# A change to a kernel

A Trainium2 kernel in raw Bass. Each change is traced through the code before it is run; then its result is given, and at the end why.

## The inputs

From the reference program:

~~~python
D_MODEL = 1024
BATCH = 1
SEQ = 256
DEPTH = 1
SSD_INNER = 2 * D_MODEL
SSD_HEAD_DIM = 64
SSD_HEADS = SSD_INNER // SSD_HEAD_DIM
SSD_GROUPS = 8
SSD_HEADS_PER_GROUP = SSD_HEADS // SSD_GROUPS
SSD_STATE = 128
SSD_CONV = 4
SSD_CHUNK = 128
SSD_CONV_DIM = SSD_INNER + 2 * SSD_GROUPS * SSD_STATE
SC_WIDTH = D_MODEL
SC_KERNEL = 3
N_EXPERTS = 64
TOP_K = 8
N_EXPERT_GROUPS = 8
TOPK_EXPERT_GROUPS = 4
D_EXPERT = 256
ROUTED_SCALE = 2.5
MOE_BLOCK = 128
LN_EPS = 1e-5
RMS_EPS = 1e-5
ALPHA = (2.0 * DEPTH) ** 0.25
BETA = (8.0 * DEPTH) ** -0.25
_IN_SIZES = (SSD_INNER, SSD_CONV_DIM, SSD_HEADS, SC_WIDTH, SC_WIDTH, SC_WIDTH, D_MODEL, D_MODEL)
IN_COLS = int(sum(_IN_SIZES))
IN_SPLITS = [int(v) for v in np.cumsum(_IN_SIZES)[:-1]]
DEPTH_2 = 2
HEAD_DIM = 64
FOX_HEADS = 8
FOX_WIDTH = FOX_HEADS * HEAD_DIM
POOL_GROUPS = 4
POOL_WINDOWS = (2, 4, 8, 16)
POOL_WIDTH = D_MODEL - FOX_WIDTH
POOL_GROUP_DIM = POOL_WIDTH // POOL_GROUPS
Q_BLOCK = 128
DECAY_LORA = 64
def setup_inputs(seed=0):
    out = dict(first_inputs(seed))
    for name, value in second_inputs(seed + 1).items():
        if name != "x":
            out[name + "_2"] = value
    return out
def setup_inputs(seed=0):
    import zlib
    import numpy as np
    out = dict(_drawn_inputs(seed))
    spreads = {}
    factors = {'ssd_conv_b': 8.0,
     'ssd_D': 7.569,
     'ssd_norm_w': 2.861,
     'hy_q_gain_2': 4.024,
     'hy_k_gain_2': 4.089,
     'rw_k_k_2': 6.462,
     'rw_ln_b_2': 6.932}
    for name, (base, spread) in spreads.items():
        noise = np.random.default_rng([zlib.crc32(name.encode()), seed]).standard_normal(out[name].shape)
        drawn = base * np.exp(spread * noise) if base else spread * noise
        out[name] = __import__('jax').numpy.asarray(drawn.astype(out[name].dtype))
    for name, factor in factors.items():
        out[name] = (out[name] * factor).astype(out[name].dtype)
    return out
~~~

## The kernel

This version passes the check below. Parts that the changes do not touch are left out, as marked.

~~~python
from contextlib import ExitStack
import concourse.bass as bass
from concourse import mybir
F32 = mybir.dt.float32
F32R = mybir.dt.float32r
I32 = mybir.dt.int32
ALU = mybir.AluOpType
ACT = mybir.ActivationFunctionType
AX_X = mybir.AxisListType.X
P = 128
T = 256
NT = T // P
D = 1024
KC = D // P
INNER = 2 * D
HEADS = 32
GROUPS = 8
HPG = HEADS // GROUPS
HD = 64
# ... lines 20 to 37 left out
TW = 2048
# ... lines 39 to 53 left out
    at, out = 0, {}
# ... lines 55 to 69 left out
EXPERTS_BEFORE = {"moe": 0, "ffn0": 1, "ffn1": 1 + D_FF // F_E}
EXPERTS_OF = {"moe": 1, "ffn0": D_FF // F_E, "ffn1": D_FF // F_E}
# ... lines 72 to 75 left out
FIRST_UNIT = starts([("solo", 8), ("pair", 16), ("quad", 40), ("over", 40)])
# ... lines 77 to 84 left out
def sets_of(i):
    n = ORDER[:i].count(ORDER[i])
    pair, quad, over = (FIRST_UNIT[name] for name in ("pair", "quad", "over"))
# ... lines 88 to 196 left out
def build(nc, a, out, dbg=None):
    with ExitStack() as ctx:
# ... lines 199 to 208 left out
        twin_r = nc.alloc_sbuf_tensor_at("twin_r", [P, TW], F32R, offset=twin_at)
        spare_at = (nc.sbuf_base + 31) // 32 * 32
        spare = ctx.enter_context(nc.sbuf_tensor("spare", [P, 2, TW], F32))
        high = nc.alloc_sbuf_tensor_at("high", [P, 2, TW], F32R, offset=spare_at)
        cst = ctx.enter_context(nc.sbuf_tensor("cst", [P, N_CONST], F32))
        small = ctx.enter_context(nc.sbuf_tensor("small", [P, 556], F32))
        ps = ctx.enter_context(nc.psum_tensor("ps", [P, BANKS, 512], F32))
        sems = {}
        def sem(name):
            if name not in sems:
                sems[name] = ctx.enter_context(nc.semaphore(name))
            return sems[name]
        def buf(i, n=1):
            return arena[:, i * TW:(i + n) * TW]
        def rbuf(i, n=1):
            return arena_r[:, (i - R_BUFS[0]) * TW:(i - R_BUFS[0] + n) * TW]
# ... lines 225 to 228 left out
        def const(name, n=P):
            return cst[:, CONST[name]:CONST[name] + n]
# ... lines 231 to 238 left out
        def sml(name, n, off=0):
            at = small_at[name] + off
            return small[:, at:at + n]
# ... lines 242 to 252 left out
        def pb(stage, i):
            return ps[:, bank(stage, i), :]
# ... lines 255 to 261 left out
        def full(eng, stage, i):
            eng.wait_ge(sem(f"ps_full{bank(stage, i)}"), use(stage, i) + 1)
# ... lines 264 to 269 left out
        def read(ins, stage, i):
            ins.then_inc(sem(f"ps_read{bank(stage, i)}"), 1)
        def was_read(eng, stage, i):
            eng.wait_ge(sem(f"ps_read{bank(stage, i)}"), use(stage, i) + 1)
# ... lines 274 to 282 left out
        def loaded(pe, stage, i, rounds=0):
# ... lines 284 to 286 left out
        def splits(stage, i, rounds=0):
# ... lines 288 to 294 left out
        class Steps:
            def __init__(self, eng, order):
                self.eng, self.order, self.counts = eng, order, {}
            def __call__(self, ins, name=None):
                name = name or self.order
                self.counts[name] = self.counts.get(name, 0) + 1
                ins.then_inc(sem(name), 1)
                self.eng.wait_ge(sem(name), self.counts[name])
            def read(self, ins, stage, i):
                ins.then_inc(sem(f"ps_read{bank(stage, i)}"), 1)
                self.eng.wait_ge(sem(f"ps_read{bank(stage, i)}"), use(stage, i) + 1)
# ... lines 306 to 327 left out
        b14, b15 = buf(14), buf(15)
# ... lines 329 to 349 left out
        rt_scores, biased, picked, gsel, part_no, unit = (pairs_of(b14[:, 128 * i:128 * (i + 1)]) for i in range(6))
# ... lines 351 to 389 left out
        y_high, y_low = (w.rearrange("p (s n) -> p s n", s=2) for w in (rbuf(3), last_r[:, 1, :]))
# ... lines 391 to 399 left out
        hid = buf(5)[:, 0:512].rearrange("p (t n) -> p t n", t=NT)
        sg = buf(5)[:, 512:1024].rearrange("p (t n) -> p t n", t=NT)
        hidT_hi, hidT_lo = (rbuf(5)[:, o:o + 512].rearrange("p (t n) -> p t n", t=NT) for o in (1024, 1536))
        hT_hi, hT_lo = feat(rbuf(4)), feat(rbuf(13))
        y_hi, y_lo = feat(rbuf(9, 2)), feat(rbuf(7, 2))
        scv_hi, scv_lo = feat(rbuf(5)), feat(rbuf(11))
# ... lines 406 to 412 stand in the diff
        def hi_of(stage, i):
            if stage in ("rw_r", "rw_k", "rw_v"):
                n = TILES[stage] + i - TILES["rw_r"]
                return own_hi["rw_r"][n] if n < 5 else [high[:, 0, :], twin_r[:, :], high[:, 1, :]][(n - 5) % 3]
            if stage in own_hi:
                return own_hi[stage][i]
            return w_hi[slot(stage, i)] if stage in ("ffn0", "ffn1") else high3[(TILES[stage] + i) % 3]
        a0_whole = feat(buf(10))
# ... lines 421 to 430 left out
        pool_w = b15[:, 256:768].rearrange("p (g n) -> p g n", g=4)
        rows2 = b15[:, 64:200]
        shifted = feat(buf(13))
        mixed_r, mixed_k, mixed_w, mixed_a, mixed_v, mixed_g = (feat(buf(i)) for i in (6, 7, 10, 11, 6, 5))
        wide_hi, wide_lo = {"rw_r": rbuf(11), "rw_k": rbuf(12), "rw_v": rbuf(7)}, {"rw_r": rbuf(6), "rw_k": rbuf(7), "rw_v": rbuf(6)}
        ka_row, rk_row = buf(10)[:, 0:D], buf(10)[:, D:2 * D]
        lora1 = buf(0, 2)[:, 0:KC * 288].rearrange("p (k n) -> p k n", n=288)
# ... lines 438 to 458 left out
        def p2(name, n, off=0):
            return sml("p2", n, P2[name] + off)
# ... lines 461 to 465 left out
        def _(sp):
# ... lines 467 to 487 left out
            for s in (3, 4, 5):
                sp.wait_ge(sem(f"w_used{s}"), (TILES["hy_in"] - 1 - s) // SLOTS + 1)
# ... lines 490 to 492 left out
            for s in (1, 2):
                sp.wait_ge(sem(f"w_used{s}"), (TILES["hy_in"] - 1 - s) // SLOTS + 1)
# ... lines 495 to 534 left out
        def _(pool):
# ... lines 536 to 543 left out
            pool.dma_start(b15[:, 616:1128], a["router_w"]).then_inc(sem("params1_in"), 16)
            row(rows1, a["rows1"]).then_inc(sem("params1_in"), 16)
            pool.dma_start(sml("p2", 100), a["p2_params"]).then_inc(sem("params1_in"), 16)
# ... lines 547 to 607 left out
            row(buf(0), a["ln2"]).then_inc(sem("ln_in"), 16)
            pool.wait_ge(sem("combined"), STEPS)
            pool.dma_start(b15[:, 768:1024], a["f_w"]).then_inc(sem("hy_params_in"), 16)
            row(b15[:, 64:200], a["rows2"]).then_inc(sem("hy_params_in"), 16)
            pool.dma_start(b15[:, 256:768], a["pool_w"]).then_inc(sem("hy_params_in"), 16)
            pool.dma_start(b14, a["bands"]).then_inc(sem("hy_params_in"), 16)
            all_read(pool, "hy_out", 4)
            pool.dma_start(buf(0, 2)[:, 0:KC * 288], a["lora1"]).then_inc(sem("lora_in"), 16)
            pool.dma_start(buf(1)[:, 512:512 + D], a["lora2"]).then_inc(sem("lora_in"), 16)
            pool.dma_start(b14[:, D:2 * D], a["g2"][0:P, :]).then_inc(sem("lora_in"), 16)
            pool.dma_start(b15[0:32, D:2 * D], a["g2"][P:160, :]).then_inc(sem("lora_in"), 16)
            row(b15[:, 0:D], a["rw_kk_ka"][:, 0:D]).then_inc(sem("kk_in"), 16)
# ... lines 620 to 637 left out
            pool_step(pool.tensor_tensor(heads(buf(11)), heads(buf(10)), spread(sml("dec", 32), HD), ALU.mult))
# ... lines 639 to 646 left out
            rest_of_tiles("rw_o", 4)
        @block.tensor
        def _(pe):
# ... lines 650 to 657 left out
            def busy_in(stage, unit, count):
                claim(pe, stage, unit)
                busy(pb(stage, unit), count)
# ... lines 661 to 694 left out
            def half_of_unit(stage, lhs, t, u, half, ready=None, quarter_ready=None):
                if half == 0:
                    claim(pe, stage, 2 * u + t)
                if ready:
                    ready(half)
                split(stage, 2 * u + half)
                for k in range(4 * half, 4 * half + 4):
                    if quarter_ready and k % 2 == 0:
                        quarter_ready(k // 2)
                    head, mm = three(pb(stage, 2 * u + t), lhs(t, k), stage, 2 * u + half,
                                     slice((k % 4) * 512, (k % 4 + 1) * 512), k == 0, k == KC - 1)
                    if k == 4 * half:
                        carry(head)
                if half:
                    filled(mm, stage, 2 * u + t)
                    if t:
                        used_late(stage, 2 * u + half)
                elif t:
                    used(mm, stage, 2 * u)
# ... lines 714 to 740 left out
            def stack(stage, w, m, parts, ready=None):
                claim(pe, stage, 0)
                groups, count = P // m, len(parts) * KC
                for n in range(count):
                    k, g = n // len(parts), n % groups
                    if ready and n % len(parts) == 0:
                        ready(k)
                    mm = pe.matmul(pb(stage, 0)[g * m:(g + 1) * m, 0:T], w[:, k, :],
                                   parts[n % len(parts)][:, k, :].bitcast(F32),
                                   start=(n < groups), stop=(n >= count - groups), skip_group_check=True)
                    if n == 0:
                        carry(mm)
                filled(mm, stage, 0)
            def stack_sums(stage, total, m):
                was_read(pe, stage, 0)
                for t in range(NT):
                    small_product(stage, 1 + t, pb(stage, 1 + t)[:, 0:m], [(stacked[:, tokens(t)], total)])
            def turn(stage, unit, blocks):
                claim(pe, stage, unit)
                for n, src in enumerate(blocks):
                    mm = pe.transpose(pb(stage, unit)[0:src.shape[1], n * P:n * P + src.shape[0]], src, ident)
                    if n == 0 and len(blocks) > 1:
                        carry(mm)
                filled(mm, stage, unit)
# ... lines 765 to 767 left out
            def turn_tile(stage, t, src=h_tok):
                for i in range(4):
                    if t == 0:
                        claim(pe, stage, i)
                    for c in range(2):
                        mm = pe.transpose(pb(stage, i)[:, (2 * c + t) * P:(2 * c + t + 1) * P],
                                          src[:, t, (2 * i + c) * P:(2 * i + c + 1) * P], ident)
                        if t == c == 0:
                            carry(mm)
                    if t == 1:
                        filled(mm, stage, i)
# ... lines 779 to 786 left out
            def tokens(t):
                return slice(t * P, (t + 1) * P)
            def experts(stage, between=None):
# ... lines 790 to 792 left out
                def gate_up(e, j, rounds, t, warm, turned=None):
                    if warm:
                        pe.wait_ge(sem(f"hid{t}"), before + e)
# ... lines 796 to 815 left out
                def turn_hidden(e, t, warm):
                    pe.wait_ge(sem(f"hid{t}"), before + e + 1)
                    if warm:
                        pe.wait_ge(sem(f"hidT{t}"), before + e)
# ... lines 820 to 824 left out
                def down(e, tile, rounds, t, first, last):
                    pe.wait_ge(sem(f"hidT{t}"), before + e + 1)
# ... lines 827 to 840 left out
                def step(e, j, rounds=0, first=False, second=False):
                    warm = not first or before > 0
                    turned = TURNED[stage] if first else None
                    gate_up(e, j, rounds, 0, warm, turned)
                    if not first:
                        turn_hidden(e - 1, 1, warm)
                        down(e - 1, down_tile(j - 1), rounds, 0, second, False)
                    gate_up(e, j, rounds, 1, warm, turned)
                    if first:
                        banks_read((0, 1, 2, 3, 6, 7))
                    turn_hidden(e, 0, warm)
                    if not first:
                        down(e - 1, down_tile(j - 1), rounds, 1, second, False)
# ... lines 854 to 1093 left out
            def four_chunks(stage):
                def ready(half):
                    was_read(pe, stage, 2 * half)
                    was_read(pe, stage, 2 * half + 1)
# ... lines 1098 to 1116 left out
            dA = sml("dA", 64).rearrange("p (t h) -> p t h", t=NT)
# ... lines 1118 to 1170 left out
            for j in range(8):
                split("ssd_out", j)
                feat_sum("ssd_out", j, j, (y_hi, y_lo), lambda k: slice(k * P, (k + 1) * P),
                         ready=None if j else lambda k: was_read(pe, "yT", k // 2))
# ... lines 1175 to 1177 left out
            for u in range(2):
                product_tok("w_o", (hT_hi, hT_lo), 2 * u, 2 * u)
# ... lines 1180 to 1188 left out
            stack("router", router_w, EXPERTS, (h2_whole,),
                  ready=lambda k: was_read(pe, "h2T", k // 2))
            busy_in("router", 1, 2)
            stack_sums("router", const("sum2", EXPERTS), EXPERTS)
            pe.wait_ge(sem("h_lo"), KC + 4)
# ... lines 1194 to 1197 left out
            count_tokens()
            shared_half(0, 1)
            pe.wait_ge(sem("marks"), 2)
            rank_experts()
            pe.wait_ge(sem("marks"), 3)
            sum_extra()
# ... lines 1204 to 1223 stand in the diff
                        src = (q_tok, k_tok)[i // 2]
                        turn("qkT", i, [src[:, t, (2 * (i % 2) + c) * P:(2 * (i % 2) + c + 1) * P]
                                        for c in range(2) for t in range(NT)])
            def logits(h):
                base, pair = HD * (h % 2), h // 2
                dst = pb("att", 3 * h)
                claim(pe, "att", 3 * h)
                q_h, k_h = qT[base:base + HD, pair, :], kTm[base:base + HD, pair, :]
# ... lines 1232 to 1236 left out
            def turn_weights(h):
                pe.wait_ge(sem("att_p"), 2 * h + 2)
                turn("att", 3 * h + 1, [att_p[:, h % 2, k * P:(k + 1) * P] for k in range(3)])
# ... lines 1240 to 1282 left out
            pe.wait_ge(sem("scaled"), 6)
            turn_pairs("f0T", 0)
            half_of_unit("hy_out", cat_of, 1, 1, 1)
            def turn_next(t):
                pe.wait_ge(sem("acc_read"), 2 * t + 2)
                pe.wait_ge(sem("scaled"), 7 + t)
# ... lines 1289 to 1295 left out
            for t, u, half in ((0, 0, 0), (0, 0, 1), (0, 1, 0), (0, 1, 1), (1, 0, 0), (1, 0, 1), (1, 1, 0), (1, 1, 1)):
                if (t, u, half) == (0, 1, 1):
                    turn_next(1)
                half_of_unit("rw_r", r_of, t, u, half,
                             quarter_ready=None if u else lambda q: pe.wait_ge(sem("variant_lo"), 4 * t + q + 1))
            for u in range(2):
                product_tok("rw_k", wide_parts("rw_k"), 2 * u, 2 * u,
                            ready=lambda half: pe.wait_ge(sem("variant_lo"), half + 9))
# ... lines 1304 to 1329 left out
            for u in range(2):
                product_tok("rw_v", wide_parts("rw_v"), 2 * u, 2 * u,
                            ready=lambda half: pe.wait_ge(sem("variant_lo"), half + 11))
# ... lines 1333 to 1522 left out
            for half in range(2):
                half_of_unit("rw_o", yo_of, 1, 0, half, yo_ready(1))
            pe.wait_ge(sem("scaled"), 9)
            turn_pairs("f1T", 0)
            for half in range(2):
                half_of_unit("rw_o", yo_of, 1, 1, half)
            experts("ffn1")
        @block.scalar
        def _(act):
# ... lines 1532 to 1539 left out
            def scaled_feat(stage, dst, gain, first, end):
                for i in range(first, end):
                    full(act, stage, i)
                    for c in range(2):
                        ins = fn(dst[:, 2 * i + c, :], pb(stage, i)[:, c * T:(c + 1) * T], ACT.Copy,
                                 scale=gain[:, 2 * i + c:2 * i + c + 1])
                        step(ins) if c == 0 else step.read(ins, stage, i)
# ... lines 1547 to 1554 stand in the diff
                for i in ((0, 1, 2) if u < 0 else (2 * u + 3, 2 * u + 4)):
                    if i < n:
                        round_tile(stage, i)
            def round_tiles(stage, *tiles):
                for i in tiles:
                    round_tile(stage, i)
            def hT_parts(stage, gain=None):
                for i in range(4):
                    full(act, stage, i)
                    if gain is None:
                        fn(rbuf(4)[:, i * 512:(i + 1) * 512], pb(stage, i), ACT.Copy).then_inc(sem("hT_hi"), 1)
                    else:
                        for c in range(2):
                            fn(hT_hi[:, 2 * i + c, :], pb(stage, i)[:, c * T:(c + 1) * T], ACT.Copy,
                               scale=gain[:, 2 * i + c:2 * i + c + 1]).then_inc(sem("hT_hi"), 1)
            def gained_hi(stage, t, gain):
                for c in range(KC):
                    unit = pair_unit(stage, t, c // 2)
                    full(act, stage, unit)
                    fn(hT_hi[:, c, t * P:(t + 1) * P], pb(stage, unit)[:, c % 2 * P:(c % 2 + 1) * P], ACT.Copy,
                       scale=gain[:, c:c + 1]).then_inc(sem("hT_hi"), 1)
            def yo_hi(t):
                for i in range(2):
                    unit = 2 * (1 - t) + i
                    full(act, "yoT", unit)
                    dst = hT_hi[:, 4 * i:4 * i + 4, P:T] if t else yo0_hi[:, 4 * i:4 * i + 4, :]
                    fn(dst, pb("yoT", unit).rearrange("p (c t) -> p c t", t=P), ACT.Copy).then_inc(sem("hT_hi"), 1)
            def stacked_sums(stage):
                full(act, stage, 0)
                step.read(fn(stacked, pb(stage, 0)[:, 0:T], ACT.Copy), stage, 0)
            def root(n, off=0):
                roots[0] += 1
                act.wait_ge(sem("root_asked"), roots[0])
                step(fn(sml("rs", n, off), sml("sq", n, off), ACT.Sqrt), "root_done")
            scales = [0]
            def centred_rows(t):
                scales[0] += 1
                act.wait_ge(sem("scale_ready"), scales[0])
                fn(x[:, t, :], x[:, t, :], ACT.Identity, bias=sml("ms", 1, t),
                   scale=sml("rs", 1, t)).then_inc(sem("scaled"), 1)
            def scaled_rows(t=0, shifted=False):
                scales[0] += 1
                act.wait_ge(sem("scale_ready"), scales[0])
                if shifted:
                    ins = fn(h_tok[:, t, :], x[:, t, :], ACT.Identity, bias=sml("ms", 1), scale=sml("rs", 1))
                else:
                    ins = fn(h_tok[:, t, :], x[:, t, :], ACT.Copy, scale=sml("rs", 1, t))
                ins.then_inc(sem("scaled"), 1)
# ... lines 1603 to 1615 left out
            def experts(stage):
                before, count = EXPERTS_BEFORE[stage], EXPERTS_OF[stage]
                def gated(e, t):
                    act.wait_ge(sem(f"gu_full{t}"), before + e + 1)
                    fn(sg[:, t, :], ps[:, 5 - t, 0:F_E], ACT.Silu).then_inc(sem(f"sg{t}"), 1)
                def hidden(e, t, warm=True):
                    act.wait_ge(sem(f"hidT_full{t}"), before + e + 1)
                    if warm:
                        act.wait_ge(sem(f"down_done{t}"), before + e)
# ... lines 1625 to 1652 left out
                if stage in NEXT:
# ... lines 1654 to 1669 left out
                    round_tile(NEXT[stage], 2)
# ... lines 1671 to 1674 left out
            def routed():
# ... lines 1676 to 1689 left out
                for i in range(STEPS):
                    full(act, "moe", mu("gu", i))
                    if i >= 2:
                        was_read(act, "moe", mu("gu", i - 2))
                    fn(sg_s[:, i % 2, :], pb("moe", mu("gu", i))[:, 0:F_E], ACT.Silu).then_inc(sem("sg_s"), 1)
                    if i:
# ... lines 1696 to 1709 stand in the diff
                    if u >= 2:
                        full(act, stage, 2 * u - 3)
                    step.read(fn(parts_of(stage, u), pb(stage, 2 * u), ACT.Copy, scale=1.0 / 32), stage, 2 * u)
            act.wait_ge(sem("c_in"), 16)
            step(fn(sml("sq", 8), sml("c", 8), ACT.Silu), "c_silu")
            root(2)
            def h1_rounded(half):
                for c in range(4 * half, 4 * half + 4):
# ... lines 1718 to 1721 left out
                    fn(hT_hi[:, c, :], h1_whole[:, c, :], ACT.Copy).then_inc(sem("hT_hi"), 1)
# ... lines 1723 to 1779 left out
            def skip(q):
# ... lines 1781 to 1783 left out
                for h in range(HPG):
                    ins = fn(y_part[:, q % 2, h * HD:(h + 1) * HD],
                             xs_tok[:, t, g * 256 + h * HD:g * 256 + (h + 1) * HD], ACT.Copy,
                             scale=row1("D", HEADS)[:, g * HPG + h:g * HPG + h + 1])
                ins.then_inc(sem("ssd_skip"), 1)
# ... lines 1789 to 1792 left out
            for q in range(16):
# ... lines 1794 to 1802 left out
                if q == 13:
                    was_read(act, "ssd", 4 * (GROUPS - 1) + 2)
                    fn(rbuf(5), buf(11), ACT.Copy).then_inc(sem("scv_hi"), 1)
# ... lines 1806 to 1816 left out
            for i in range(8):
                full(act, "yT", i)
                for c in range(2):
                    fn(y_hi[:, 2 * i + c, :], pb("yT", i)[:, c * T:(c + 1) * T], ACT.Copy,
                       scale=sp_param("norm_w", 16)[:, 2 * i + c:2 * i + c + 1]).then_inc(sem("y_hi"), 1)
            for j in (1, 2):
                round_tile("ssd_out", j, turn=True)
            for j in range(8):
                act.wait_ge(sem("merged"), j + 1)
                fn(hT_hi[:, j, :], ga[:, j, :], ACT.Copy).then_inc(sem("hi_w_o"), 1)
# ... lines 1827 to 1840 left out
            root(1, 1)
# ... lines 1842 to 1844 left out
            round_tile("moe", 0)
# ... lines 1846 to 1848 left out
            for i in range(4):
                if i == 2:
                    stacked_sums("router")
                was_read(act, "h2T", i)
                fn(rbuf(4)[:, i * 512:(i + 1) * 512], buf(10)[:, i * 512:(i + 1) * 512],
                   ACT.Copy).then_inc(sem("hT_hi"), 1)
# ... lines 1855 to 1857 left out
            gate_half(0, "gate2a")
            round_tile("moe", 1)
            modulated(act, "ada2", 1)
            act.dma_start(h2_rows.rearrange("(t p) n -> p t n", p=P), h_tok).then_inc(sem("h2_stored"), 16)
            round_tile("moe", 2)
            warm(ACT.Silu)
# ... lines 1864 to 1895 stand in the diff
                    act.wait_ge(sem(f"w_used{slot('hy_in', 8)}"), (TILES["hy_in"] + 8) // SLOTS + 1)
                    round_tile("hy_out", 1)
                act.wait_ge(sem("hy_scale"), i % 2 + 1)
                full(act, "hy_in", i)
                step.read(fn(hy[i // 2][:, i % 2, :], pb("hy_in", i), ACT.Sigmoid if i // 2 == 3 else ACT.Copy,
                             scale=sml("hs", 1, i % 2)), "hy_in", i)
# ... lines 1902 to 1909 left out
            for h in range(FOX_H):
# ... lines 1911 to 1913 left out
                step(fn(att_p[:, h % 2, 0:P], att_l[:, h % 2, 0, P:2 * P], ACT.Exp, bias=sml("rs", 1, 2 * h),
                        accum_out=sml("sq", 1, 2 * h)), "att_p")
                step(fn(att_p[:, h % 2, P:3 * P], att_l[:, h % 2, 1, :], ACT.Exp, bias=sml("rs", 1, 2 * h + 1),
# ... lines 1917 to 1927 left out
            fn(rbuf(4)[:, 0:D], buf(13)[:, 0:D], ACT.Copy).then_inc(sem("hi_catT"), 1)
            for i in range(2):
                full(act, "attT", i)
                fn(rbuf(4)[:, D + i * 512:D + (i + 1) * 512], pb("attT", i), ACT.Copy).then_inc(sem("hi_catT"), 1)
            round_tiles("hy_out", 2, 3)
            round_tiles("ffn0", 0, 1)
# ... lines 1934 to 1940 left out
            def next_cols(t, *qs):
                gain = p2("mix_norm", 8, 8)
                for q in qs:
# ... lines 1944 to 1946 left out
                    for c in (2 * q, 2 * q + 1):
                        ins = fn(hT[:, c, t * P:(t + 1) * P], pb("r0T", unit)[:, c % 4 * P:(c % 4 + 1) * P], ACT.Copy,
                                 scale=gain[:, c:c + 1])
                    if q % 2:
                        read(ins, "r0T", unit)
                    else:
                        ins.then_inc(sem("r0_ready"), 1)
            def round_quarter(t, q):
                act.wait_ge(sem("variant"), 4 * t + q + 1)
                at = (slice(None), slice(2 * q, 2 * q + 2), slice(t * P, (t + 1) * P))
                fn(feat(rbuf(11))[at], mixed_r[at], ACT.Copy).then_inc(sem("variant_hi"), 1)
# ... lines 1958 to 1965 left out
            round_tile("rw_r", 3)
# ... lines 1967 to 1979 left out
            round_tile("rw_r", 4)
            round_halves("rw_k", buf(7), 9)
            round_tile("rw_r", 5)
            wide_out("rw_r", r_tok, 1)
            wide_out("rw_r", r_tok, 3)
            round_tile("rw_r", 6)
# ... lines 1986 to 1988 left out
            round_tile("rw_r", 9)
# ... lines 1990 to 1992 left out
            round_tile("rw_r", 10)
# ... lines 1994 to 2016 left out
            round_tile("rw_r", 11)
# ... lines 2018 to 2062 left out
            round_tiles("rw_o", 0, 1)
            level(3, 2)
            round_tile("rw_o", 2)
# ... lines 2066 to 2073 left out
            round_tile("rw_o", 3)
# ... lines 2075 to 2077 left out
            round_tiles("ffn1", 0, 1)
# ... lines 2079 to 2086 left out
        def _(dve):
            step = Steps(dve, "dve_order")
            ts, tt, stt = dve.tensor_scalar, dve.tensor_tensor, dve.scalar_tensor_tensor
            M, A, S = ALU.mult, ALU.add, ALU.subtract
# ... lines 2091 to 2097 left out
            def half_moments(src, t, half):
                step(dve.bn_stats(sml("st", 6, 12 * t + 6 * half), src[:, t, half * 512:(half + 1) * 512]))
                if half:
                    step(dve.bn_aggr(sml("mv", 2, 2 * t), sml("st", 12, 12 * t)))
# ... lines 2102 to 2113 left out
            def ask_deviation(t):
                step(ts(sml("sq", 1, t), mv[:, t, 1:2], EPS, None, A), "root_asked")
# ... lines 2116 to 2118 left out
            def centre(t):
                inverse_root(1, t)
                step(stt(out=sml("ms", 1, t), in0=mv[:, t, 0:1], scalar=-1.0, in1=sml("rs", 1, t), op0=M, op1=M),
                     "scale_ready")
# ... lines 2123 to 2130 left out
            scaled_seen = [0]
            def norm_with_gain(gain, bias, name, ask, answer):
                for t in range(NT):
                    scaled_seen[0] += 1
                    dve.wait_ge(sem("scaled"), scaled_seen[0])
# ... lines 2136 to 2159 left out
            def rest_of_tile(stage, i, rounds=0):
                s = slot(stage, i)
                dve.wait_ge(sem(f"w_hi{s}"), splits(stage, i, rounds))
                tt(ring_lo[:, s, :], ring[:, s, :], hi_of(stage, i).bitcast(F32), S).then_inc(sem(f"w_split{s}"), 1)
            def rest_ahead(stage, u, n):
                for i in ((0, 1, 2) if u < 0 else (2 * u + 3, 2 * u + 4)):
                    if i < n:
                        rest_of_tile(stage, i)
# ... lines 2168 to 2170 left out
            hT_hi_seen = [0]
            def hT_parts(stage, gain=None, lo=13):
                for i in range(4):
                    chunks = 1 if gain is None else 2
                    hT_hi_seen[0] += chunks
                    dve.wait_ge(sem("hT_hi"), hT_hi_seen[0])
                    for c in range(chunks):
# ... lines 2178 to 2180 left out
                        else:
                            j = 2 * i + c
                            ins = stt(out=hT_lo[:, j, :], in0=pb(stage, i)[:, c * T:(c + 1) * T],
                                      scalar=gain[:, j:j + 1], in1=hT_hi[:, j, :].bitcast(F32), op0=M, op1=S)
                            step(ins) if c == 0 else step.read(ins, stage, i)
            def gained_lo(stage, t, gain):
                for c in range(KC):
                    if c % 2 == 0:
                        hT_hi_seen[0] += 2
                        dve.wait_ge(sem("hT_hi"), hT_hi_seen[0])
                    unit = pair_unit(stage, t, c // 2)
                    at = slice(t * P, (t + 1) * P)
                    ins = stt(out=hT_lo[:, c, at], in0=pb(stage, unit)[:, c % 2 * P:(c % 2 + 1) * P],
# ... lines 2194 to 2196 left out
            def yo_lo(t):
                for i in range(2):
                    unit = 2 * (1 - t) + i
                    hT_hi_seen[0] += 1
                    dve.wait_ge(sem("hT_hi"), hT_hi_seen[0])
# ... lines 2202 to 2204 left out
            def log1p_exp(e, ln, tmp, dst):
                step(ts(tmp, e, 1.0, -1.0, A, A))
                step(ts(dst, tmp, 0.0, None, ALU.is_equal))
                step(tt(tmp, tmp, dst, A))
                step(tt(dst, dst, e, M))
                step(dve.reciprocal(tmp, tmp))
                step(tt(tmp, tmp, e, M))
                step(tt(tmp, tmp, ln, M))
                step(tt(dst, dst, tmp, A))
# ... lines 2214 to 2250 left out
                rest_of_tile("moe", 2)
# ... lines 2252 to 2264 left out
            def experts(stage):
                before, count = EXPERTS_BEFORE[stage], EXPERTS_OF[stage]
                def weighed(e, t):
                    dve.wait_ge(sem(f"sg{t}"), before + e + 1)
                    stt(out=hid[:, t, :], in0=ps[:, 5 - t, F_E:2 * F_E], scalar=sml("one", 1), in1=sg[:, t, :],
                        op0=M, op1=M).then_inc(sem(f"hid{t}"), 1)
                def hidden(e, t):
                    dve.wait_ge(sem(f"hidT_hi{t}"), before + e + 1)
                    tt(hidT_lo[:, t, :], ps[:, 6 + t, 0:T], hidT_hi[:, t, :].bitcast(F32), S).then_inc(sem(f"hidT{t}"), 1)
# ... lines 2274 to 2327 left out
            def h1_sums(half):
                for c in range(4 * half, 4 * half + 4):
                    if c % 2 == 0:
                        full(dve, "h1T", c // 2)
                    ins = ts(h1_whole[:, c, :], pb("h1T", c // 2)[:, c % 2 * T:(c % 2 + 1) * T], h1_cols[:, c:c + 1],
# ... lines 2333 to 2335 left out
                    else:
                        ins.then_inc(sem("h1_whole"), 1)
            def h1_rest(half):
                for c in range(4 * half, 4 * half + 4):
                    hT_hi_seen[0] += 1
                    dve.wait_ge(sem("hT_hi"), hT_hi_seen[0])
                    tt(h1_lo[:, c, :], h1_whole[:, c, :], hT_hi[:, c, :].bitcast(F32), S).then_inc(sem("h_lo"), 1)
            def z0_rest(k):
# ... lines 2344 to 2348 left out
                tt(ring_lo[:, s, cols], ring[:, s, cols], hi_of("z", 0)[:, cols].bitcast(F32),
                   S).then_inc(sem("z0_split" if k < 3 else f"w_split{s}"), 1)
# ... lines 2351 to 2363 left out
            dt, dA, dec = sml("dt", 64), sml("dA", 64), sml("dec", 64)
# ... lines 2365 to 2445 left out
            for i in range(8):
                dve.wait_ge(sem("y_hi"), 2 * i + 2)
                for c in range(2):
                    j = 2 * i + c
                    ins = stt(out=y_lo[:, j, :], in0=pb("yT", i)[:, c * T:(c + 1) * T],
# ... lines 2451 to 2483 left out
            dve.wait_ge(sem("scaled"), scaled_seen[0])
# ... lines 2485 to 2488 left out
            rest_of_tile("moe", 0)
            for i in range(4):
                at = slice(i * 512, (i + 1) * 512)
                hT_hi_seen[0] += 1
                dve.wait_ge(sem("hT_hi"), hT_hi_seen[0])
                was_read(dve, "h2T", i)
                tt(rbuf(13)[:, at], buf(10)[:, at], rbuf(4)[:, at].bitcast(F32), S).then_inc(sem("h_lo"), 1)
# ... lines 2496 to 2527 left out
            rest_of_tile("moe", 1)
# ... lines 2529 to 2565 left out
                read(dve.tensor_copy(x_cols[:, 4:8, :], pb("moe", mu("x", i, 1)).rearrange(
                    "p (k n) -> p k n", n=P)), "moe", mu("x", i, 1))
# ... lines 2568 to 2586 left out
            def y_rest(i):
                if i >= 2:
                    dve.wait_ge(sem("combined"), i - 1)
                for n in range(2):
                    dve.wait_ge(sem("y_high"), 2 * i + n + 1)
                    cols = slice(n * 512, (n + 1) * 512)
                    read(tt(y_low[:, i % 2, cols], pb("moe", mu("y", i, n)), y_high[:, i % 2, cols].bitcast(F32), S),
# ... lines 2594 to 2602 left out
            for i in range(STEPS):
# ... lines 2604 to 2606 left out
                read(stt(out=hid_s[:, i % 2, :], in0=pb("moe", mu("gu", i))[:, F_E:2 * F_E],
                         scalar=gate_tab[:, row_of(i):row_of(i) + 1], in1=sg_s[:, i % 2, :],
                         op0=M, op1=M), "moe", mu("gu", i))
                if i:
                    y_rest(i - 1)
                if i + 1 < STEPS:
                    x_half(i + 1)
# ... lines 2614 to 2621 stand in the diff
                part = merged_rows[:, t, :]
                if t == 0:
                    dve.wait_ge(sem("combined"), STEPS)
                step(tt(part[:, 0:D], ps[:, 2 * t:2 * t + 2, :].rearrange("p b n -> p (b n)"), mod_gate[:, 0:D], M))
# ... lines 2626 to 2668 stand in the diff
                full(dve, "f", 1 + t)
# ... lines 2670 to 2685 stand in the diff
            step(tt(qk[:, 0:16, :], qk[:, 0:16, :], rows(rows2[:, FOX_H:FOX_H + HD], 16), M))
            step(tt(qk[:, 16:32, :], qk[:, 16:32, :], rows(rows2[:, FOX_H + HD:FOX_H + 2 * HD], 16), M), "qk_ready")
            rest_of_tile("hy_in", 8)
            for h in range(FOX_H):
                lf0, lf1 = lf[:, h:h + 1], lf[:, FOX_H + h:FOX_H + h + 1]
                step(ts(fgate[:, h, 0:P], gt, lf0, None, M), "fgate")
                step(ts(fgate[:, h, P:2 * P], ones, lf1, None, M), "fgate")
                step(ts(fgate[:, h, 2 * P:3 * P], gt, lf1, None, M), "fgate")
            rest_of_tile("hy_in", 9)
            rest_of_tiles("hy_out", 0, 1)
            def row_max(h):
# ... lines 2697 to 2701 left out
                step.read(tt(att_l[:, h % 2, :, P:2 * P], src[:, 0:3:2, :], rows(const("neg"), NT), A), "att", 3 * h)
                step(dve.tensor_reduce(sml("ms", 2), att_l[:, h % 2, :, :], AX_X, ALU.max))
                step(ts(sml("rs", 2, 2 * h), sml("ms", 2), -1.0, None, M), "att_max")
            def attend(h):
# ... lines 2706 to 2708 left out
                for t in range(NT):
                    ins = stt(out=att_tok[:, t, cols], in0=pb("att", 3 * h + 2)[:, t * HD:(t + 1) * HD],
# ... lines 2711 to 2726 left out
            rest_of_tiles("hy_out", 2, 3)
            rest_of_tiles("ffn0", 0, 1)
# ... lines 2729 to 2741 left out
                    rest_of_tiles("ffn1", 0, 1)
# ... lines 2743 to 2775 left out
            rest_of_tile("rw_r", 1)
# ... lines 2777 to 2786 left out
            rest_of_tile("rw_r", 2)
            sums_added("ffn0", 1)
            inverse_rms(1)
            rest_of_tile("rw_r", 3)
# ... lines 2791 to 2804 left out
            rest_of_tile("rw_r", 4)
# ... lines 2806 to 2808 left out
            rest_of_tile("rw_r", 5)
            full(dve, "rw_r", 3)
            mixed(mixed_a, 4)
            rest_of_tile("rw_r", 6)
            mixed(mixed_v, 3)
            rest_of_tile("rw_r", 7)
            dve.wait_ge(sem(f"w_used{slot('rw_k', 0)}"), TILES["rw_k"] // SLOTS + 1)
            mixed(mixed_g, 5)
            rest_of_tiles("rw_r", 8, 9)
# ... lines 2818 to 2841 left out
            rest_of_tile("rw_r", 10)
# ... lines 2843 to 2851 left out
            step(dve.tensor_reduce(sml("dec", 32), heads(buf(0)), AX_X, A))
            rest_of_tile("rw_r", 11)
# ... lines 2854 to 2882 left out
            def masked_products(q):
                for i in range(4):
                    full(dve, "rk", rk("ab", q, i))
                    pair = mq[q].rearrange("p (i j) (k s) n -> p i j k (s n)", j=2, k=2)[:, 2 * (i // 2):2 * (i // 2) + 2, i % 2, :, :]
# ... lines 2887 to 3002 left out
    at = [0]
# ... lines 3004 to 3067 left out
        for unit, col in {"solo": ((0, 0),), "mixed": ((0, 0), (1, 2 * GROUP)), "narrow": ((0, 0), (1, GROUP))}[ORDER[i]]:
# ... lines 3069 to 3123 left out
~~~

## The check

Each version is built for the chip and then run in the instruction-level simulator with its race detector on. The run must end, and the outputs must be finite and agree with the reference within bounds. A version can fail by a data race, a semaphore race, a deadlock, NaN or inf, wrong values, a read of memory that it has not written, or a refusal by the build. The simulator fills memory that was never written with NaN and refuses most reads of bytes that still belong to an earlier tile.

## Change 1, to the kernel above

~~~diff
--- before.py
+++ after.py
@@ -406,7 +406,8 @@
         h1_lo = feat(rbuf(3))
         w_hi = [rbuf(i) for i in (9, 10, 11, 12, 7, 8)]
         high3 = [high[:, 0, :], high[:, 1, :], twin_r[:, :]]
-        own_hi = {"hy_out": [high[:, 1, :], twin_r[:, :], high[:, 0, :], rbuf(7)],
+        own_hi = {"hy_in": [(high[:, 0, :], high[:, 1, :], twin_r[:, :], rbuf(11))[n] for n in (0, 1, 2, 3, 0, 1, 2, 3, 0, 2)],
+                  "hy_out": [high[:, 1, :], high[:, 0, :], twin_r[:, :], rbuf(7)],
                   "rw_r": [twin_r[:, :], high[:, 0, :], high[:, 1, :], rbuf(9), rbuf(5)],
                   "rw_o": [twin_r[:, :], last_r[:, 1, :], rbuf(8), high[:, 1, :]]}
         yo0_hi, yo0_lo = (rbuf(12)[:, o:o + D].rearrange("p (c t) -> p c t", t=P) for o in (0, D))
@@ -1204,20 +1205,35 @@
             shared_half(1, 1)
             experts("moe")
             routed()
+            def a0_of(t, k):
+                return hT_hi[:, k, tokens(t)], hT_lo[:, k, tokens(t)]
+            def a0_ready(t):
+                def ready(q):
+                    if q % 2:
+                        was_read(pe, "a0T", 2 * t + q // 2)
+                    else:
+                        pe.wait_ge(sem("a0_lo"), 2 * t + q // 2 + 1)
+                return ready
+            def turn_a0(t):
+                pe.wait_ge(sem("scaled"), 4 + t)
+                for i in range(2):
+                    turn("a0T", 2 * t + i, [x[:, t, (4 * i + c) * P:(4 * i + c + 1) * P] for c in range(4)])
             busy_in("a0T", 0, 8)
-            pe.wait_ge(sem("scaled"), 4)
-            turn_tile("a0T", 0, x)
-            busy_in("f", 0, 2)
-            pe.wait_ge(sem("scaled"), 5)
-            turn_tile("a0T", 1, x)
-            busy_in("f", 0, 1)
+            turn_a0(0)
+            for half in range(2):
+                half_of_unit("hy_in", a0_of, 0, 0, half, quarter_ready=a0_ready(0))
+            half_of_unit("hy_in", a0_of, 0, 1, 0)
+            turn_a0(1)
+            half_of_unit("hy_in", a0_of, 0, 1, 1)
+            for half in range(2):
+                half_of_unit("hy_in", a0_of, 1, 0, half, quarter_ready=a0_ready(1))
             pe.wait_ge(sem("hy_params_in"), 64)
-            stack("f", b15[:, 768:1024].rearrange("p (k m) -> p k m", m=HEADS), HEADS, (hT_hi, hT_lo),
-                  ready=lambda k: pe.wait_ge(sem("a0_lo"), k + 1))
-            for u in range(5):
+            stack("f", b15[:, 768:1024].rearrange("p (k m) -> p k m", m=HEADS), HEADS, (hT_hi, hT_lo))
+            for half in range(2):
+                half_of_unit("hy_in", a0_of, 1, 1, half)
+            stack_sums("f", const("sum4", HEADS), HEADS)
+            for u in range(2, 5):
                 product_tok("hy_in", (hT_hi, hT_lo), 2 * u, 2 * u)
-                if u == 0:
-                    stack_sums("f", const("sum4", HEADS), HEADS)
                 if u == 3:
                     pe.wait_ge(sem("qk_ready"), 1)
                     for i in range(4):
@@ -1547,8 +1563,9 @@
             def round_tile(stage, i, rounds=0, turn=False):
                 loaded(act, stage, i, rounds)
                 s = slot(stage, i)
-                before = {5: 1, 6: 1, 7: 2}.get(i, i - 3) if stage == "rw_r" else i - 3
-                if turn or (stage not in ("ffn0", "ffn1", "moe", "hy_out", "rw_o") and i >= (5 if stage == "rw_r" else 3)):
+                before = {"rw_r": {5: 1, 6: 1, 7: 2}, "hy_in": {9: 6}}.get(stage, {}).get(i, i - (4 if stage == "hy_in" else 3))
+                if turn or (stage not in ("ffn0", "ffn1", "moe", "hy_out", "rw_o")
+                            and i >= {"rw_r": 5, "hy_in": 4}.get(stage, 3)):
                     act.wait_ge(sem(f"w_used{slot(stage, before)}"), (TILES[stage] + before) // SLOTS + 1)
                 fn(hi_of(stage, i), ring[:, s, :], ACT.Copy).then_inc(sem(f"w_hi{s}"), 1)
             def round_ahead(stage, u, n):
@@ -1696,14 +1713,15 @@
                         y_rounded(i - 1)
                     if i + 1 < STEPS:
                         x_half(i + 1)
+                    else:
+                        round_tile("hy_in", 0)
                     full(act, "moe", mu("hid", i))
                     if i >= 2:
                         full(act, "moe", mu("y", i - 2, 1))
                     read(fn(hid_cols[:, i % 2, :, :], pb("moe", mu("hid", i))[:, 0:256].rearrange(
                         "p (f n) -> p f n", f=2), ACT.Copy), "moe", mu("hid", i))
-                round_tile("hy_in", 0)
+                round_tile("hy_in", 1)
                 y_rounded(STEPS - 1)
-                round_tile("hy_in", 1)
             def partial_sums(stage, *us):
                 for u in us:
                     full(act, stage, 2 * u)
@@ -1864,32 +1882,40 @@
             act.wait_ge(sem("h2_stored"), 16)
             experts("moe")
             routed()
+            def a0_hi(t):
+                for c in range(KC):
+                    unit = 2 * t + c // 4
+                    full(act, "a0T", unit)
+                    fn(hT_hi[:, c, t * P:(t + 1) * P], pb("a0T", unit)[:, c % 4 * P:(c % 4 + 1) * P], ACT.Identity,
+                       scale=p2("ln2", 1, c), bias=p2("ln2", 1, 8 + c)).then_inc(sem("hT_hi"), 1)
+            root(1, 0)
+            centred_rows(0)
+            a0_hi(0)
+            round_tile("hy_in", 2)
+            root(1, 1)
+            centred_rows(1)
+            round_tile("hy_in", 3)
+            a0_hi(1)
             for t in range(NT):
-                root(1, t)
-                centred_rows(t)
-            for c in range(KC):
-                if c % 2:
-                    was_read(act, "a0T", c // 2)
-                else:
-                    act.wait_ge(sem("a0_whole"), c // 2 + 1)
-                fn(hT_hi[:, c, :], a0_whole[:, c, :], ACT.Copy).then_inc(sem("hT_hi"), 1)
-            round_tile("hy_in", 2)
-            stacked_sums("f")
-            for t in range(NT):
-                round_tile("hy_in", 3 + t)
                 root_of_squares(t)
             hy = [q_tok, k_tok, v_tok, og, u_tok]
             for i in range(10):
+                if i == 0:
+                    round_tile("hy_in", 4)
                 if i == 2:
+                    round_tile("hy_in", 5)
+                if i == 3:
+                    stacked_sums("f")
+                    round_tile("hy_in", 6)
+                if i == 4:
+                    round_tile("hy_in", 7)
                     act.wait_ge(sem("f_abs"), 1)
                     step(fn(sml("dA", 16), sml("dA", 16), ACT.Exp, scale=-1.0))
                     step(fn(sml("dec", 16), sml("dA", 16), ACT.Ln, bias=1.0), "f_ln")
-                if i == 4:
-                    round_tile("hy_in", 7)
                     root(32)
                     round_tile("hy_in", 8)
-                elif i % 2 == 0 and i:
-                    round_ahead("hy_in", i // 2, 10)
+                if i == 6:
+                    round_tile("hy_in", 9)
                 if i == 8:
                     act.wait_ge(sem(f"w_used{slot('hy_in', 7)}"), (TILES["hy_in"] + 7) // SLOTS + 1)
                     round_tile("hy_out", 0)
@@ -2614,8 +2640,9 @@
             dve.wait_ge(sem("params1_in"), 80)
             step(tt(p2("ln2", 16).rearrange("p (s n) -> p s n", s=2), p2("ln2", 16).rearrange("p (s n) -> p s n", s=2),
                     rows(p2("mix_norm", 8), 2), M))
+            rest_of_tile("hy_in", 0)
             y_rest(STEPS - 1)
-            rest_of_tile("hy_in", 0)
+            rest_of_tile("hy_in", 1)
             for stage in ("gate2a", "gate2b"):
                 was_read(dve, stage, 1)
             for t in range(NT):
@@ -2626,43 +2653,48 @@
                 if t:
                     centre(0)
                 step(stt(out=x[:, t, :], in0=x[:, t, :], scalar=ALPHA, in1=part[:, 0:D], op0=M, op1=A))
-                for n in range(2):
-                    half_moments(x, t, n)
-                ask_deviation(t)
+                half_moments(x, t, 0)
+                if t == 0:
+                    half_moments(x, t, 1)
+                    ask_deviation(t)
+            scaled_seen[0] += NT
+            gain, bias = p2("ln2", 8), p2("ln2", 8, 8)
+            def a0_half(t, i):
+                unit, at = 2 * t + i, slice(t * P, (t + 1) * P)
+                full(dve, "a0T", unit)
+                for c in range(4 * i, 4 * i + 4):
+                    ins = ts(a0_whole[:, c, at], pb("a0T", unit)[:, c % 4 * P:(c % 4 + 1) * P], gain[:, c:c + 1],
+                             bias[:, c:c + 1], M, A)
+                step(ins)
+                for c in (4 * i, 4 * i + 2):
+                    hT_hi_seen[0] += 2
+                    dve.wait_ge(sem("hT_hi"), hT_hi_seen[0])
+                    ins = tt(hT_lo[:, c:c + 2, at], a0_whole[:, c:c + 2, at], hT_hi[:, c:c + 2, at].bitcast(F32), S)
+                    if c == 4 * i:
+                        ins.then_inc(sem("a0_lo"), 1)
+                    else:
+                        read(ins, "a0T", unit)
+            a0_half(0, 0)
+            a0_half(0, 1)
+            half_moments(x, 1, 1)
+            ask_deviation(1)
             centre(1)
-            scaled_seen[0] += NT
-            rest_of_tile("hy_in", 1)
-            gain, bias = p2("ln2", 8), p2("ln2", 8, 8)
-            def a0_sum(i):
-                full(dve, "a0T", i)
-                for c in range(2 * i, 2 * i + 2):
-                    ins = ts(a0_whole[:, c, :], pb("a0T", i)[:, c % 2 * T:(c % 2 + 1) * T], gain[:, c:c + 1],
-                             bias[:, c:c + 1], M, A)
-                    if c % 2:
-                        read(ins, "a0T", i)
-                    else:
-                        ins.then_inc(sem("a0_whole"), 1)
-            def a0_rest(i):
-                for c in range(2 * i, 2 * i + 2):
-                    hT_hi_seen[0] += 1
-                    dve.wait_ge(sem("hT_hi"), hT_hi_seen[0])
-                    tt(hT_lo[:, c, :], a0_whole[:, c, :], hT_hi[:, c, :].bitcast(F32), S).then_inc(sem("a0_lo"), 1)
-            for i in range(4):
-                a0_sum(i)
-                if i:
-                    a0_rest(i - 1)
-            a0_rest(3)
             rest_of_tile("hy_in", 2)
+            rest_of_tile("hy_in", 3)
+            a0_half(1, 0)
+            a0_half(1, 1)
             dve.wait_ge(sem("ln_in"), 32)
             dve.wait_ge(sem("scaled"), scaled_seen[0])
             for t in range(NT):
                 step(tt(x[:, t, :], x[:, t, :], buf(0)[:, 0:D], M))
                 step(tt(x[:, t, :], x[:, t, :], buf(0)[:, D:2 * D], A), "root_asked")
-                rest_of_tile("hy_in", 3 + t)
             for t in range(NT):
                 roots[0] += 1
                 dve.wait_ge(sem("root_done"), roots[0])
                 step(dve.reciprocal(sml("hs", 1, t), sml("rs", 1, t)), "hy_scale")
+            rest_of_tile("hy_in", 4)
+            rest_of_tile("hy_in", 5)
+            rest_of_tile("hy_in", 6)
             lf = sml("dt", 16)
             dve.wait_ge(sem("hy_params_in"), 64)
             for t in range(NT):
@@ -2670,16 +2702,15 @@
                 step.read(stt(out=lf[:, t * FOX_H:(t + 1) * FOX_H], in0=pb("f", 1 + t)[:, 0:FOX_H], scalar=sml("hs", 1, t),
                               in1=rows2[:, 0:FOX_H], op0=M, op1=A), "f", 1 + t)
             step(stt(out=sml("dA", 16), in0=lf, scalar=-1.0, in1=lf, op0=M, op1=ALU.max), "f_abs")
-            dve.wait_ge(sem("f_ln"), 1)
-            log1p_exp(sml("dA", 16), sml("dec", 16), sml("dec", 16, 16), sml("dec", 16, 32))
-            step(stt(out=lf, in0=lf, scalar=0.0, in1=sml("dec", 16, 32), op0=ALU.min, op1=S))
-            rest_ahead("hy_in", 1, 10)
             qk = heads(buf(5))
             all_read(dve, "hy_in", 4)
             step(tt(heads(buf(12)), qk, qk, M))
             step(dve.tensor_reduce(sml("sq", 32), heads(buf(12)), AX_X, A))
             step(ts(sml("sq", 32), sml("sq", 32), 1.0 / HD, RMS_EPS_2, M, A), "root_asked")
             rest_of_tile("hy_in", 7)
+            dve.wait_ge(sem("f_ln"), 1)
+            log1p_exp(sml("dA", 16), sml("dec", 16), sml("dec", 16, 16), sml("dec", 16, 32))
+            step(stt(out=lf, in0=lf, scalar=0.0, in1=sml("dec", 16, 32), op0=ALU.min, op1=S))
             inverse_root(32)
             step(ts(sml("rs", 16), sml("rs", 16), HD ** -0.5, None, M))
             step(tt(qk, qk, spread(sml("rs", 32), HD), M))
~~~

### Trace

1. Hunks in diff order.
 - Operand tables: `own_hi` gains `hy_in` (ten entries over `high` 0, `high` 1, `twin_r`, `rbuf(11)`); `hy_out` 1 and 2 swap.
 - PE: `a0T` is turned per token tile; `hy_in` tiles 0-3 run through `half_of_unit`; `f` is stacked between units and summed later.
 - ACT `round_tile`: wait distance 4 for `hy_in`, 6 for tile 9.
 - ACT `routed`: `hy_in` 0 moves into the last trip, and 1 before `y_rounded`.
 - ACT body: `a0_hi` reads PSUM directly with scale and bias; rounding is spread over the `i` loop.
 - DVE: rest 0 and 1 move; `a0_half` replaces `a0_sum`/`a0_rest`; `log1p_exp` moves after rest 7.

2. High-part buffers. The index list is 0,1,2,3,0,1,2,3,0,2. Is any overwritten early? Tiles 4, 5, 6, 7 wait for `w_used` of 0, 1, 2, 3, the owners of the same buffers. Tile 8 waits for 4, owner of `high` 0. Tile 9 takes `twin_r`, owner 6, and `{9: 6}` names 6. Tiles 0-3 wait for nothing, as `i >= 4` says. `hy_out` 0 takes `high` 1 (last owner tile 5) after the wait on tile 7. `hy_out` 1 takes `high` 0 (owner 8) after the wait on tile 8. `hy_out` 2 takes `twin_r` (owner 9) after `full(act, "attT", i)`, and PE issues that after the `hy_in` products. The mapping closes.

3. `rbuf(11)` and an earlier write to `high` 0 remain. The printed layout puts q and k in buf 5, squares in 12, `a0_whole` in 10, `hT` in 4 and 13, gains in 0. Nothing printed occupies 11 during `hy_in`; `mixed_a` and `wide_hi["rw_r"]` come later. The routed stage's buffers are left out, so that point rests on unseen lines.

4. `a0T` fill. `turn_a0(t)` waits `scaled` >= 4 + t and fills units 2t and 2t+1, each with four 128-column blocks, 512 fp32, one bank. Chunk c sits in unit `2 * t + c // 4` at columns `c % 4 * P`. `a0_hi` and `a0_half` use the same formula. Shapes match.

5. Semaphore `hT_hi`. ACT increments once per chunk: 8 for t=0, 16 in all. DVE adds 2 per pair: `a0_half(0,0)` reaches +2, +4; `(0,1)` +6, +8; `(1,1)` ends at +16. Order on ACT is chunks 0-7 of t=0, then t=1, so each wait names the exact pair. Later users go on from the running counter, which agrees with ACT's total.

6. PE readiness. `quarter_ready` gets q = 0..3. For t=0: q=0 waits `a0_lo` >= 1 (chunks 0-1), q=1 waits `was_read` of unit 0 (chunks 2-3), q=2 waits `a0_lo` >= 2, q=3 unit 1. For t=1: 3, unit 2, 4, unit 3. DVE increments `a0_lo` at c = 4i and `ps_read` at 4i+2, four times each. Each rests on the `hT_hi` wait, so the high part is covered too. `stack("f", ...)` loses its `ready`, but it follows `half_of_unit` for (1,0), whose q=3 already waited for the last pair.

7. ACT reads `p2("ln2")`, formerly read by DVE only. DVE scales it with `step(tt(p2("ln2", 16)...` before `centre(0)`. `centred_rows(0)` waits `scale_ready`, which `centre` raises after that completed step. ACT's read is ordered.

8. Is `x` overwritten while PE turns it? DVE's `x * buf(0)` follows the four `a0_half` calls, which waited `full` on units 0-3. The transposes have ended by then. ACT centres `x[:, 1]` only after `centre(1)`, hence after `half_moments(x, 1, 1)`.

9. Deadlock, start. DVE needs `a0T` 0 in `a0_half(0,0)`. PE needs `scaled` 4, from ACT's `centred_rows(0)`, which needs `centre(0)`, issued before. `centre(1)` needs `root(1, 1)`, which ACT issues after `a0_hi(0)` and round 2; neither waits for DVE's later work. PE's (0,1,0) needs rest 2, after `centre(1)`; `turn_a0(1)` needs `scaled` 5; (0,1,1) needs rest 3. All move forward.

10. Deadlock, middle and end. ACT i=0 round 4 waits for tile 0, released in PE (1,0,0), which needs `a0_half(1,0)`; DVE reaches that without ACT's round 4. ACT i=0 and 1 need `hy_scale`, given before rest 4. At i=2, round 5 needs tile 1, released by (1,0,1). At i=3, `stacked_sums("f")` needs PE's `stack`, already issued; round 6 needs tile 2, from (1,1,0). PE then waits for `f` 0 read, done by ACT. At i=4, round 7 needs tile 3, from (1,1,1); `f_abs` comes after rest 6 and `f` 1-2, which are available. DVE's `all_read(dve, "hy_in", 4)` is met after ACT i=3, `root_asked` for 32 precedes the `f_ln` wait, rest 7 precedes it as well, and ACT raises `f_ln` before `root(32)`. Round 8 needs tile 4, from u=2, whose parts 4 and 5 are split. Round 9 at i=6 needs tile 6, from u=3, before PE's `qk_ready` wait. No cycle appears.

11. Routed tail. ACT rounds 0 in the last trip, then `hid`, then 1, then `y_rounded`. DVE runs rest 0, `y_rest`, rest 1, each behind its ACT counterpart. This holds if tile 0's load does not wait on the last routed trip; the `sp` lines visible wait on `w_used` of earlier tiles only.

12. PSUM banks. Claim order becomes units 0, 2, 1, 3, with `f` sums after them. The table behind `bank` and `use` is left out and unchanged. If `f` 1-2 shared banks with units 2-3, the counts would cross; the printed lines do not show it.

13. Do two engines read one bank at once? ACT's `a0_hi` and DVE's first `ts` in `a0_half` both start on `full` of the same unit, and nothing separates them. The Trainium skill's PSUM page says that reads by ScalarE and VectorE of one bank and quadrant collide on the chip. The older `gained_lo` and `hT_parts` wait for ACT before reading. Two reads are no data race in bytes, both only read, and no value changes in a simulator that orders by writes. Whether the checker raises this pairing is not settled. Release is sound: `read(ins, "a0T", unit)` follows the `hT_hi` waits, so PE's next claim follows both readers.

14. Weighing. Counters, indices, buffer owners and engine order close on printed lines. The riskiest access is the shared read of `a0T` by ACT and DVE; its reuse is closed by DVE's wait on `hT_hi` before `ps_read`, but simultaneous reading stays open. A bank-conflict report is the main alternative, followed by the unseen bank plan. The forecast is a pass, with moderate confidence.

Verdict before the run: it passes the check (chance of passing: 60 in 100).

### Result

The version failed with a data race.

~~~text
PsumBankConflict: PSUM bank conflict (core 0): DVE READ(ps) and the earlier Activation READ(ps) both use PSUM bank 6, partitions 0-31, and nothing orders them: the earlier instruction is Activation instruction #508 and engine DVE is only synchronized with Activation instructions through #504.
Prior Instruction I-17866 : ACT Activation wait:S[ps_full6]>=82 out=[dt.float32r@arena_r_50_set+2816:[[22528, 128], [1, 128]]] in=[dt.float32@ps_set+3456:[[4096, 128], [1, 128]], dt.float32@small_set+535:[[556, 128], [1, 1]], dt.float32@small_set+527:[[556, 128], [1, 1]], 0] func=ActivationFunctionType.Identity  update:S[hT_hi]++1
Current Instruction I-20603 : DVE TensorScalarPtr wait:S[ps_full6]>=82 out=[dt.float32@arena_set+20480:[[32768, 128], [1, 128]]] in=[dt.float32@ps_set+3072:[[4096, 128], [1, 128]], dt.float32@small_set+524:[[556, 128], [1, 1]], dt.float32@small_set+532:[[556, 128], [1, 1]]] op0=AluOpType.mult reverse0=False op1=AluOpType.add reverse1=False apply_transpose=False is_tensor_scalar_addr=False is_scalar_tensor_tensor=False is_tensor_tensor_scan=False negate_second_output=False 
~~~

## Trying a fix

Step 13 found this pairing. Bank 6 is one `a0T` unit: Activation's `ps_set+3456` is chunk 3 in `a0_hi(0)`, DVE's `ps_set+3072` is chunk 0 in `a0_half`. Both wait only for `ps_full6` >= 82; the `hT_hi` wait that would order them stands after DVE's PSUM reads.

~~~diff
--- before.py
+++ after.py
@@ -2663,4 +2663,6 @@
                 unit, at = 2 * t + i, slice(t * P, (t + 1) * P)
                 full(dve, "a0T", unit)
+                hT_hi_seen[0] += 4
+                dve.wait_ge(sem("hT_hi"), hT_hi_seen[0])
                 for c in range(4 * i, 4 * i + 4):
                     ins = ts(a0_whole[:, c, at], pb("a0T", unit)[:, c % 4 * P:(c % 4 + 1) * P], gain[:, c:c + 1],
@@ -2668,6 +2670,4 @@
                 step(ins)
                 for c in (4 * i, 4 * i + 2):
-                    hT_hi_seen[0] += 2
-                    dve.wait_ge(sem("hT_hi"), hT_hi_seen[0])
                     ins = tt(hT_lo[:, c:c + 2, at], a0_whole[:, c:c + 2, at], hT_hi[:, c:c + 2, at].bitcast(F32), S)
                     if c == 4 * i:
~~~

ACT makes four `hT_hi` increments per unit, so one wait on +4 puts all its reads of the bank before DVE's first; the total stays 16. `a0_hi` needs only `full` and earlier work, never the `a0_half` of its own unit, so no cycle arises. `a0_lo` and `ps_read` still follow both parts. What remains is later code that the first run never reached: `rbuf(11)`, which likely is free, and the unseen bank plan. Chance of passing: 72 in 100.

The patched version passed the check.

The pass confirms that waiting for the unit's four `hT_hi` increments before the first `ts` orders the two engines' reads, and that the later waits on pairs were not needed. It cures the fault; the patched version was not run on a chip. It gives up the overlap of DVE's four `ts` with ACT's copies of the same unit, which the bank rule does not allow, and the `a0_lo` of each unit now also waits for all four.

## Why change 1 failed

The rule comes from the message and the PSUM page: accesses by two engines to one bank and quadrant need an order, reads included. Before the change DVE alone read the `a0T` units; ACT copied `a0_whole` from SBUF after DVE's `a0_whole` or `ps_read` increment.

That page measures such reads raising `PSUM_COLLISION`, mostly with wrong data, so on a chip the results would be at risk if they overlap.

The trace in hindsight. Step 13 found the exact pair and left it open. It wrote "Two reads are no data race in bytes, both only read, and no value changes in a simulator that orders by writes", an assumption about the checker. The run reported the bank conflict as a data race, and the PSUM page, which the step cited, includes reads against reads and says that colliding readers mostly get wrong data. "Whether the checker raises this pairing is not settled" was therefore no ground for a pass. The same step had noted that `gained_lo` and `hT_parts` wait for ACT before reading; the wait missing before the first `ts` was visible.

Step 14 then placed a conflict that no semaphore prevents below a pass. Its claim that "engine order" closes on printed lines is false for this pair. Step 2's "The mapping closes" held: the patched version leaves those lines unchanged and passes, and step 3 named the part that rests on unseen lines. Step 1's "6 for tile 9" is wrong as a wait distance: `{9: 6}` names tile 6, a distance of 3, as step 2 read it.

To carry over. When a change makes ScalarE read a PSUM unit that VectorE also reads, look for a wait, or a chain of waits, that orders the two reads themselves; a shared wait on the unit's fill orders neither against the other, and unordered reads of one bank and quadrant by two engines conflict, whichever columns they read.
